# A change to a kernel

A Trainium2 kernel in raw Bass. Each change is traced through the code before it is run; then its result is given, and at the end why.

## The inputs

From the reference program:

~~~python
D_MODEL = 1024
BATCH = 1
SEQ = 1024
DEPTH = 1
DEC_BATCH = 8
DEC_SEQ = 4
PAST_LEN = 256
PAGE_SIZE = 128
MIX_WIDTH = D_MODEL
M_HEADS = 4
M_HEAD_DIM = MIX_WIDTH // 2 // M_HEADS
M_WIDTH = M_HEADS * M_HEAD_DIM
M_CHUNK = 64
A_HEADS = 8
A_HEAD_DIM = (MIX_WIDTH - M_WIDTH) // A_HEADS
A_WIDTH = A_HEADS * A_HEAD_DIM
IDX_HEADS = 8
IDX_DIM = 64
TOPK_MAX = 256
Q_BLOCK = 128
ROPE_THETA = 500000.0
ROT_FRACTION = 4
D_FF = -(-8 * D_MODEL // (3 * 256)) * 256
ALPHA = (2 * DEPTH) ** 0.25
BETA = (8 * DEPTH) ** -0.25
LN_EPS = 1e-5
IN_SPLITS = (M_WIDTH, M_WIDTH, M_WIDTH, M_WIDTH, M_HEADS, M_HEADS,
             A_WIDTH, A_WIDTH, A_WIDTH,
             IDX_HEADS * IDX_DIM, IDX_DIM, IDX_HEADS)
IN_DIM = sum(IN_SPLITS)
kernel_name = "hymba_mlstm_dsa_deepnorm_step"
_drawn_inputs = setup_inputs
def setup_inputs(seed: int = 0) -> dict:
    key = jax.random.key(seed)
    ks = jax.random.split(key, 24)
    n_pages = PAST_LEN // PAGE_SIZE
    n_used = DEC_BATCH * n_pages
    n_pool = n_used + n_used // 4
    nrm = lambda k, shape, scale: jax.random.normal(k, shape, jnp.float32) * scale
    f_bias = jnp.linspace(3.0, 6.0, M_HEADS, dtype=jnp.float32)
    b_gate = jnp.concatenate([nrm(ks[10], (DEPTH, M_HEADS), 0.1),
                              f_bias[None, :] + nrm(ks[11], (DEPTH, M_HEADS), 0.1)], axis=-1)
    return {
        "x_prompt": nrm(ks[0], (BATCH, SEQ, D_MODEL), 1.0),
        "x_sample": nrm(ks[1], (DEC_BATCH, DEC_SEQ, D_MODEL), 1.0),
        "cache_k": nrm(ks[2], (DEPTH, n_pool, PAGE_SIZE, A_HEADS, A_HEAD_DIM), 1.0),
        "cache_v": nrm(ks[3], (DEPTH, n_pool, PAGE_SIZE, A_HEADS, A_HEAD_DIM), 1.0),
        "cache_kidx": nrm(ks[4], (DEPTH, n_pool, PAGE_SIZE, IDX_DIM), 1.0),
        "state_C": nrm(ks[5], (DEPTH, DEC_BATCH, M_HEADS, M_HEAD_DIM, M_HEAD_DIM), 0.1),
        "state_n": nrm(ks[6], (DEPTH, DEC_BATCH, M_HEADS, M_HEAD_DIM), 0.1),
        "state_m": nrm(ks[7], (DEPTH, DEC_BATCH, M_HEADS), 1.0),
        "page_table": jax.random.permutation(ks[8], n_pool)[:n_used].reshape(DEC_BATCH, n_pages).astype(jnp.int32),
        "w_in": nrm(ks[9], (DEPTH, D_MODEL, IN_DIM), D_MODEL ** -0.5),
        "b_gate": b_gate,
        "w_out": nrm(ks[12], (DEPTH, MIX_WIDTH, D_MODEL), MIX_WIDTH ** -0.5 * BETA),
        "ln1_g": 1.0 + nrm(ks[13], (DEPTH, D_MODEL), 0.05),
        "ln1_b": nrm(ks[14], (DEPTH, D_MODEL), 0.02),
        "w_gate": nrm(ks[15], (DEPTH, D_MODEL, D_FF), D_MODEL ** -0.5),
        "w_up": nrm(ks[16], (DEPTH, D_MODEL, D_FF), D_MODEL ** -0.5),
        "w_down": nrm(ks[17], (DEPTH, D_FF, D_MODEL), D_FF ** -0.5 * BETA),
        "ln2_g": 1.0 + nrm(ks[18], (DEPTH, D_MODEL), 0.05),
        "ln2_b": nrm(ks[19], (DEPTH, D_MODEL), 0.02),
    }
def setup_inputs(seed=0):
    import zlib
    import numpy as np
    out = dict(_drawn_inputs(seed))
    spreads = {}
    factors = {'ln1_b': 2.748, 'ln2_b': 2.846}
    for name, (base, spread) in spreads.items():
        noise = np.random.default_rng([zlib.crc32(name.encode()), seed]).standard_normal(out[name].shape)
        drawn = base * np.exp(spread * noise) if base else spread * noise
        out[name] = __import__('jax').numpy.asarray(drawn.astype(out[name].dtype))
    for name, factor in factors.items():
        out[name] = (out[name] * factor).astype(out[name].dtype)
    return out
~~~

## The kernel

This version passes the check below. Parts that the changes do not touch are left out, as marked.

~~~python
import concourse.bass as bass
from concourse import mybir
from contextlib import ExitStack
F32 = mybir.dt.float32
F32R = mybir.dt.float32r
I32 = mybir.dt.int32
ALU = mybir.AluOpType
ACT = mybir.ActivationFunctionType
P = 128
D = 1024
KD = D // P
SEQ = 1024
# ... lines 13 to 15 left out
TILES = SEQ // P + 1
LAST = TILES - 1
CH = T // 3
MH = 4
AH, AD = 8, 64
AW = AH * AD
# ... lines 22 to 32 left out
IDX_D = 64
NSM = IDX_D + AH
# ... lines 35 to 42 left out
def build(nc, x_prompt, x_sample, cache_k, cache_v, cache_kidx, state_C, state_n, state_m, page_table,
# ... lines 44 to 49 left out
    with ctx:
# ... lines 51 to 63 left out
        ident, causal, causal_t, ones = (sq[:, c, :] for c in range(4))
# ... lines 65 to 72 left out
        iw = take(TILES * AH).rearrange("p (i h) -> p i h", h=AH)
# ... lines 74 to 83 left out
        qT = mixT[:, 4:8, :]
# ... lines 85 to 96 left out
        widths = [(i + 1) * P for i in range(TILES - 1)]
        score_flat = take(sum(widths[FIRST_SPARSE:]), "scores")
        score_at = top[0] - sum(widths[FIRST_SPARSE:])
        score, at = {}, 0
        for i in range(FIRST_SPARSE, TILES - 1):
            score[i] = score_flat[:, at:at + widths[i]]
            at += widths[i]
# ... lines 104 to 106 left out
        ropet = take(AH // 2 * 32)
# ... lines 108 to 131 left out
        PS = [ctx.enter_context(nc.psum_tensor(f"bank{i}", [P, 512], F32)) for i in range(8)]
        square_in = sem("square_in")
        const_in = sem("const_in")
        x_in = [sem(f"x_in{s}") for s in range(3)]
        x_low = sem("x_low")
        w_in_s, w_hi, w_lo = sem("w_in"), sem("w_hi"), sem("w_lo")
        wsm_in, wsm_hi, wsm_lo = sem("wsm_in"), sem("wsm_hi"), sem("wsm_lo")
        fstored = [sem(f"fstored{s}") for s in range(FST)]
        kix_in = sem("kix_in")
        wcol_in = sem("wcol_in")
        filled, freed = sem("filled"), sem("freed")
        roped, rope_step = sem("roped"), sem("rope_step")
        stored = [sem(f"stored{s}") for s in range(STG)]
        scored = sem("scored")
        causal_done = sem("causal_done")
        topk_step, topk_turn = sem("topk_step"), sem("topk_turn")
        zeroed = sem("zeroed")
        wsel_done = sem("wsel_done")
        masks_done = sem("masks_done")
        big = ["iq", "ak", "aq", "av", "mv", "mk", "mq", "mo"]
        col = dict(iq=IQ, ak=AK, aq=AQ, av=AV, mv=MV, mk=MK, mq=MQ, mo=MO)
        units = [(g, u) for g in big for u in range(2)]
        unit_no = {unit: n for n, unit in enumerate(units)}
        jobs = [("xT", i, j) for i in range(TILES) for j in range(2)]
        def tm_jobs(g, u, turned):
            out = []
            for i in range(TILES):
                out.append(("tm", g, u, i))
                if turned and i >= 2:
                    out.append(("tr", g, u, i - 2))
            return out + ([("tr", g, u, TILES - 2), ("tr", g, u, TILES - 1)] if turned else [])
        jobs += tm_jobs("iq", 0, True) + tm_jobs("iq", 1, True)
        jobs += [("ikf", c) for c in range(3)] + tm_jobs("ik", 0, True)
        for i in range(FIRST_SPARSE, TILES - 1):
            jobs += [("idx", i, h, c) for h in range(AH) for c in range(-(-widths[i] // 512))]
        jobs += [("kxT", q) for q in range(4)] + [("idxd", g) for g in range(2)] + [("scd",)]
        for g in ("ak", "aq", "av", "mv"):
            jobs += tm_jobs(g, 0, g in ("ak", "aq")) + tm_jobs(g, 1, g in ("ak", "aq"))
        jobs += [("gate", w, c) for w in range(2) for c in range(3)]
        for g in ("mk", "mq", "mo"):
            jobs += [("fm", g, m, c) for m in range(4) for c in range(3)]
        pos = {job: n for n, job in enumerate(jobs)}
        fm_no = {job: n for n, job in enumerate(j for j in jobs if j[0] == "fm")}
        unit_end = {}
        for n, j in enumerate(jobs):
            if j[0] == "tm" and j[1] != "ik":
                unit_end[unit_no[j[1], j[2]]] = n
            elif j[0] == "fm":
                unit_end[unit_no[j[1], j[2] // 2]] = n
        staged = [j for j in jobs if j[0] == "tm"]
        stage_no = {j: s for s, j in enumerate(staged)}
        rope_jobs = [j for j in staged if j[1] in ("iq", "ik", "ak", "aq")]
        rope_no = {j: r for r, j in enumerate(rope_jobs)}
        store_jobs = [j for j in staged if j[1] in ("ik", "ak", "av", "mv")]
        store_no, seen = {}, [0] * STG
        for j in store_jobs:
            seen[stage_no[j] % STG] += 1
            store_no[j] = seen[stage_no[j] % STG]
        idx_jobs = [j for j in jobs if j[0] == "idx"]
        idx_no = {j: r for r, j in enumerate(idx_jobs)}
        turned_into = dict(iq=iqT, ik=kiT, ak=kT, aq=qT)
        def tile_cols(i):
            return slice(i * P, i * P + rows(i))
        n_sparse = LAST - FIRST_SPARSE
        top[0] = work1
        masked = take(2 * SEQ).rearrange("p (s n) -> p s n", s=2)
        probT = take(2 * SEQ).rearrange("p (s j n) -> p s j n", s=2, j=LAST)
        att_out = take(2 * AW).rearrange("p (s n) -> p s n", s=2)
        kraw_at = top[0]
        kraw = take(2 * PAGES * AW).rearrange("p (s j n) -> p s j n", s=2, j=PAGES)
        prob_s = take(SC_W)
        probT_s = take(3 * P).rearrange("p (j n) -> p j n", n=P)
        negmax = take(4)
        rowsum = take(2 * AH).rearrange("p (s h) -> p s h", s=2)
        rinv = take(2 * AH).rearrange("p (s h) -> p s h", s=2)
        vpage = [flat[:, 0:4 * PAGES * AW].rearrange("p (b j n) -> p b j n", b=4, j=PAGES)
                 for flat in (score_flat, kT_flat)]
        kpT = masked.rearrange("p s n -> p (s n)")[:, 0:2 * 4 * PAST].rearrange("p (s q n) -> p s q n", s=2, q=4)
        kT_new = put("kT_new", stage_at + 1568, 4 * SMP).rearrange("p (q n) -> p q n", q=4)
        dense01 = stage_flat[:, 0:3 * P]
        steps2 = [(i, h) for i in range(LAST) for h in range(AH)]
        N2 = len(steps2)
# ... lines 214 to 219 stand in the diff
            return dense01[:, 0:P] if i == 0 else dense01[:, P:3 * P]
        v_loaded = sem("v_loaded")
        dense_ready = sem("dense_ready")
        att_scores, att_masked, att_exp = sem("att_scores"), sem("att_masked"), sem("att_exp")
        att_turned, att_left, att_right = sem("att_turned"), sem("att_left"), sem("att_right")
        att_values, att_scaled, att_oT, att_put = sem("att_values"), sem("att_scaled"), sem("att_oT"), sem("att_put")
        neg_step = sem("neg_step")
        turned_before = [0] * (N2 + 1)
        for n, (i, h) in enumerate(steps2):
            turned_before[n + 1] = turned_before[n] + 1 + (widths[i] > 512)
        def pe_attention(pe):
            pe.wait_ge(freed, len(jobs))
# ... lines 232 to 242 stand in the diff
                i, h = steps2[n]
                pe.wait_ge(att_exp, n + 1)
                for c in range(-(-widths[i] // 512)):
                    if c == 0 and n >= 1:
                        pe.wait_ge(att_left, n)
                    if c == 1 and wide[n] >= 1:
# ... lines 249 to 255 stand in the diff
                if n == 0:
                    pe.wait_ge(v_loaded, 16 * TILES)
                pe.wait_ge(att_left, n + 1)
                if wide[n + 1] > wide[n]:
                    pe.wait_ge(att_right, wide[n + 1])
                if h == 0 and i:
                    pe.wait_ge(att_scaled, i)
                for j in range(i + 1):
                    mm = pe.matmul(PS[6][:, h * AD:(h + 1) * AD], probT[:, n % 2, j, :],
                                   v_tm[:, j, h * AD:(h + 1) * AD], start=(j == 0), stop=(j == i))
                mm.then_inc(att_values, 1)
            def out_turn(i):
                pe.wait_ge(att_scaled, i + 1)
                if i:
                    pe.wait_ge(att_put, i)
# ... lines 271 to 285 stand in the diff
            dve.memset(dense01[:, P:2 * P], 0.0).then_inc(dense_ready, 1)
            dve.tensor_copy(dense01[:, 0:P], causal).then_inc(dense_ready, 1)
            dve.tensor_copy(dense01[:, 2 * P:3 * P], causal).then_inc(dense_ready, 1)
# ... lines 289 to 305 stand in the diff
                    dve.wait_ge(neg_step, base + nc_)
                    if nc_ == 2:
                        dve.scalar_tensor_tensor(out=m8[:, 2:3], in0=m8[:, 0:1], scalar=1.0, in1=m8[:, 1:2],
                                                 op0=ALU.mult, op1=ALU.max).then_inc(neg_step, 1)
                    else:
                        dve.tensor_copy(m8[:, 2:3], m8[:, 0:1]).then_inc(neg_step, 1)
# ... lines 312 to 327 stand in the diff
                        dve.wait_ge(att_oT, i - 1)
                    dve.tensor_tensor(att_out[:, i % 2, :].rearrange("p (h n) -> p h n", h=AH),
                                      PS[6][:, :].rearrange("p (h n) -> p h n", h=AH),
# ... lines 331 to 355 stand in the diff
        def sp_attention(sp):
            sp.wait_ge(filled, len(jobs))
            for i in range(TILES):
                r = rows(i)
                src = v_prompt[0, 0, i * P:(i + 1) * P].rearrange("t h n -> t (h n)") if i < LAST else \
                    v_sample[0].rearrange("b t h n -> (b t) (h n)")
                sp.dma_start(v_tm[0:r, i, :], src).then_inc(v_loaded, 16)
            sp.dma_start(m_prev[0:MH, LAST:LAST + NB], state_m[0].rearrange("b h -> h b"),
                         allow_slow_non_contiguous=True).then_inc(m_in, 16)
            for i in range(TILES):
                sp.dma_start(mv_tm[0:rows(i), i, :], mv_dram[i * P:i * P + rows(i), :]).then_inc(mv_loaded, 16)
            for n, dst in enumerate((mkT, mixT[:, 0:4, :], moT)):
                sp.dma_start(dst, fm_dram[n].rearrange("m p t -> p m t")).then_inc(fm_loaded, 16)
        kpage_in = [sem(f"kpage_in{s}") for s in range(2)]
        vpage_in = [sem(f"vpage_in{g}") for g in range(2)]
        mv_loaded, fm_loaded = sem("mv_loaded"), sem("fm_loaded")
        smp_kT, smp_kput = sem("smp_kT"), sem("smp_kput")
        smp_mask, smp_scores, smp_exp, smp_norm = sem("smp_mask"), sem("smp_scores"), sem("smp_exp"), sem("smp_norm")
        smp_turned, smp_put, smp_values, smp_out = sem("smp_turned"), sem("smp_put"), sem("smp_values"), sem("smp_out")
        smp_step = sem("smp_step")
        def load_page(sp, cache, b, j, dst, done):
            page = sp.value_load(ptab[0:1, b * PAGES + j:b * PAGES + j + 1], min_val=0, max_val=cache.shape[1] - 1)
            sp.dma_start(dst, cache[0, bass.ds(page, 1)].rearrange("a p h n -> (a p) (h n)")).then_inc(done, 16)
        def load_keys(sp, b):
            if b >= 2:
                sp.wait_ge(smp_kT, 2 * (b - 1))
            for j in range(PAGES):
                load_page(sp, cache_k, b, j, kraw[:, b % 2, j, :], kpage_in[b % 2])
        def sp_samples(sp):
            for b in range(NB):
                if b < 4:
                    words = (b + 1) * PAGES * AW
                    i = min(i for i in score if sum(widths[FIRST_SPARSE:i + 1]) >= words)
                    sp.wait_ge(att_masked, AH * (i + 1))
                elif b == 4:
                    sp.wait_ge(att_scores, N2)
                for j in range(PAGES):
                    load_page(sp, cache_v, b, j, vpage[b // 4][:, b % 4, j, :], vpage_in[b // 4])
                if b >= 3 and b - 1 < NB:
                    load_keys(sp, b - 1)
            load_keys(sp, NB - 1)
        def pe_samples(pe):
            pe.wait_ge(att_masked, N2)
            pe.wait_ge(att_left, N2)
            pe.wait_ge(att_right, wide[N2])
            pe.wait_ge(att_put, LAST)
            for g in range(2):
                S = PS[4 + g]
                pe.wait_ge(masks_done, n_sparse + 1)
                pe.matmul(S[:, 0:SC_W], expand[:, g, :], scd[0:SMP, :], start=True, stop=False, skip_group_check=True)
                for b4 in range(4):
                    b = 4 * g + b4
                    pe.wait_ge(kpage_in[b % 2], 16 * PAGES * (b // 2 + 1))
                    for j in range(PAGES):
                        n = PAGES * b + j
                        if n >= 2:
                            pe.wait_ge(smp_kput, n - 1)
                        for q in range(4):
                            mm = pe.transpose(PS[n % 2][:, q * P:(q + 1) * P], kraw[:, b % 2, j, q * P:(q + 1) * P], ident)
                        mm.then_inc(smp_kT, 1)
                    pe.wait_ge(smp_kput, PAGES * (b + 1))
                    o = S[32 * b4:32 * b4 + 32]
                    for q in range(4):
                        pe.matmul(o[:, 0:PAST], qbd[:, q, b, :], kpT[:, b % 2, q, :], start=False, stop=False,
                                  skip_group_check=True, tile_position=(0, 32 * b4))
                    for q in range(4):
                        mm = pe.matmul(o[:, PAST:SC_W], qbd[:, q, b, :], kT_new[:, q, :], start=False, stop=(q == 3),
                                       skip_group_check=True, tile_position=(0, 32 * b4))
                    mm.then_inc(smp_scores, 1)
                pe.wait_ge(smp_norm, g + 1)
                if g:
                    pe.wait_ge(smp_put, g)
                for j in range(PAGES):
                    pe.transpose(PS[2][:, j * P:(j + 1) * P], prob_s[:, j * P:(j + 1) * P], ident)
                pe.transpose(PS[2][0:SMP, PAGES * P:3 * P], prob_s[:, PAST:SC_W], ident).then_inc(smp_turned, 1)
                pe.wait_ge(smp_put, g + 1)
                pe.wait_ge(vpage_in[g], 16 * PAGES * 4)
                for b4 in range(4):
                    for q in range(4):
                        o = PS[6 + g][:, (4 * b4 + q) * SMP:(4 * b4 + q + 1) * SMP]
# ... lines 436 to 440 left out
        def act_samples(act):
            act.wait_ge(att_turned, turned_before[N2])
            for g in range(2):
# ... lines 444 to 453 left out
                act.activation(prob_s, PS[4 + g][:, 0:SC_W], ACT.Exp, bias=negmax[:, 2:3], scale=float(AD ** -0.5),
                               accum_out=negmax[:, 3:4]).then_inc(smp_exp, 1)
# ... lines 456 to 460 left out
        def dve_samples(dve):
            for g in range(2):
# ... lines 463 to 467 left out
                dve.tensor_scalar(negmax[:, 2:3], m8[:, 0:1], -(AD ** -0.5), None, ALU.mult).then_inc(smp_mask, 1)
                dve.wait_ge(smp_exp, g + 1)
                dve.reciprocal(m8[:, 1:2], negmax[:, 3:4]).then_inc(smp_step, 1)
# ... lines 471 to 473 left out
                for h in range(AH):
                    lo = 64 * (h % 2)
                    src = PS[6 + g][lo:lo + 64, :].rearrange("p (b q n) -> p b q n", b=4, q=4)
                    c = dve.tensor_copy(qT[lo:lo + 64, h // 2, SEQ + 16 * g:SEQ + 16 * g + 16]
# ... lines 478 to 487 left out
        for word in (kT_at, work0):
            sets.append([put(f"spread_{word}_{r}", word + r * T, T) for r in range(3)])
# ... lines 490 to 587 left out
        def act_rows(act):
            act.wait_ge(row_step, 1)
            act.activation(m_row, b_row, ACT.Exp, scale=-1.0).then_inc(row_act, 1)
            act.wait_ge(row_act, 1)
            act.activation(b_row, m_row, ACT.Ln, bias=log_one[0:MH, :]).then_inc(row_act, 1)
# ... lines 593 to 597 left out
        def pe_columns(pe):
# ... lines 599 to 604 left out
            for c in range(CK):
                pe.transpose(PS[3][0:rows(c), c * MH:(c + 1) * MH], a_row[:, tile_cols(c)], ident[0:MH, 0:MH])
            pe.transpose(PS[3][:, 64:64 + NB * MH], n_rows[0:NB * MH, :], ident[0:NB * MH, 0:NB * MH])\
                .then_inc(a_turned, 1)
            pe.wait_ge(a_put, 1)
        def pe_mlstm(pe):
# ... lines 611 to 617 left out
            def scores(h, s):
                w = 3 * h + s
                if w:
                    pe.wait_ge(st_done, w)
                    pe.wait_ge(kw_done, w)
                for i, c in enumerate(range(4 * s, min(4 * s + 4, CK))):
                    r = rows(c)
                    pe.matmul(PS[2][0:r, i * P:i * P + r], mkT[:, h, tile_cols(c)], mixT[:, h, tile_cols(c)],
                              start=True, stop=True)
                    mm = pe.transpose(PS[3][0:r, i * P:(i + 1) * P], mkT[:, h, tile_cols(c)], ident)
                mm.then_inc(st_ps, 1)
# ... lines 629 to 646 left out
            def outputs(h, s):
# ... lines 648 to 654 left out
                if s < 2:
# ... lines 656 to 658 left out
                    for i in range(4):
                        c = 4 * s + i
                        o, q = slice(i * P, (i + 1) * P), qg[:, h % 2, tile_cols(c)]
                        pe.matmul(num[:, o], mv_tm[:, c, hs_], st[:, tile_cols(c)], start=True, stop=(c == 0),
# ... lines 663 to 686 left out
            scores(0, 0)
            for h in range(MH):
# ... lines 689 to 691 left out
                scores(h, 1)
# ... lines 693 to 696 left out
                scores(h, 2)
# ... lines 698 to 701 left out
                if more:
                    scores(h + 1, 0)
# ... lines 704 to 707 left out
            pe.transpose(PS[0][0:NB * MH + MH, 0:P], n_all, ident).then_inc(n_back, 1)
        def act_mlstm(act):
            def spread(h, part):
# ... lines 711 to 714 left out
                for c in range(3):
                    n = 9 * h + 3 * part + c
                    act.wait_ge(bc_filled, n + 1)
                    act.activation(sets[h % 2][part][:, c * CH:(c + 1) * CH], PS[n % 2][:, 0:CH],
                                   (ACT.Copy, ACT.Exp, ACT.Exp)[part], scale=(1.0, 1.0, -1.0)[part]).then_inc(bc_freed, 1)
            def weights(h):
                wt = sets[h % 2][0]
                act.wait_ge(wt_arg, h + 1)
                for c in range(CK):
                    r = rows(c)
                    e = act.activation(wt[0:r, tile_cols(c)], wt[0:r, tile_cols(c)], ACT.Exp, bias=acol[0:r, c, h:h + 1])
                e.then_inc(wt_exp, 1)
                act.wait_ge(wt_exp, h + 1)
            def keys(h, s):
# ... lines 729 to 733 left out
                if s < 2:
                    for i in range(4):
                        c = 4 * s + i
                        e = act.activation(kw[:, c, :], PS[3][:, i * P:(i + 1) * P], ACT.Copy,
                                           scale=wt[:, (c + 1) * P - 1:(c + 1) * P])
                else:
                    for b in range(NB):
                        t = SEQ + NT * b + NT - 1
                        e = act.activation(kw_smp[0:SMP, b, :], PS[3][0:SMP, 0:P], ACT.Copy, scale=wt[0:SMP, t:t + 1])
# ... lines 743 to 881 left out
        gain, bias_ = (put(f"norm_{n}", HS0 + 4 * T + r * D, D) for r, n in enumerate(("gain", "bias")))
# ... lines 883 to 920 left out
        def pe_out(pe):
# ... lines 922 to 935 left out
            def turn(j, u):
                pe.wait_ge(y_put, j * 6 + (6 + 3 * u + 3))
                for g in range(3):
                    pe.wait_ge(added, j * 6 + (3 * u + g + 1))
                    for i in range(4 * g, min(4 * g + 4, TILES)):
                        mm = pe.transpose(PS[6 + (3 * u + g) % 2][0:rows(i), (i % 4) * P:(i % 4 + 1) * P],
                                          o_y[:, u, tile_cols(i)], ident)
                    mm.then_inc(turned, 1)
            product(0, 0, True)
            with pe.Fori(0, MD // 2 - 1) as j:
                product(j, 1)
                turn(j, 0)
                product(j + 1, 0)
                turn(j, 1)
            product(MD // 2 - 1, 1)
            turn(MD // 2 - 1, 0)
            turn(MD // 2 - 1, 1)
# ... lines 953 to 976 left out
        def dve_out(dve):
# ... lines 978 to 982 left out
            def add(j, u):
                for g in range(3):
# ... lines 985 to 992 left out
                    dve.scalar_tensor_tensor(out=x, in0=x, scalar=float(ALPHA), in1=y, op0=ALU.mult, op1=ALU.add)\
# ... lines 994 to 1020 left out
        def dve_x1(dve):
# ... lines 1022 to 1030 left out
            dve.tensor_scalar(rstd, moments[:, :, 1], float(EPS), None, ALU.add).then_inc(nm["var_in"], 1)
# ... lines 1032 to 1034 left out
            for i in range(TILES + 2):
# ... lines 1036 to 1040 left out
                if i >= 2:
                    for g in range(2):
                        n = 2 * (i - 2) + g
                        dve.wait_ge(nm["nput"], n + 1)
                        x = y_acc[:, 4 * g:4 * g + 4, tile_cols(i - 2)]
                        hi, lo = (xs[:, s, 4 * g:4 * g + 4, tile_cols(i - 2)] for s in range(2))
                        dve.tensor_copy(hi, x).then_inc(x1_hi, 1)
                        dve.wait_ge(x1_hi, n + 1)
                        dve.tensor_tensor(lo, x, hi.bitcast(F32), ALU.subtract).then_inc(x1_lo, 1)
# ... lines 1050 to 1052 left out
        def pe_x1(pe, n):
# ... lines 1054 to 1059 left out
            for k in range(4):
                mm = pe.transpose(PS[6 + n % 2][:, k * P:k * P + r], x_tm[0:r, i, (4 * g + k) * P:(4 * g + k + 1) * P],
                                  ident[0:r, 0:r])
            mm.then_inc(nm["nT"], 1)
        def act_x1(act):
            nm = norms["first"]
            act.wait_ge(nm["gb_in"], 32)
            for n in range(2 * TILES):
                i, g = divmod(n, 2)
                act.wait_ge(nm["nT"], n + 1)
                for k in range(4):
                    m = 4 * g + k
                    a = act.activation(y_acc[:, m, tile_cols(i)], PS[6 + n % 2][:, k * P:k * P + rows(i)], ACT.Identity,
                                       bias=bias_col[:, m:m + 1], scale=gain_col[:, m:m + 1])
                a.then_inc(nm["nput"], 1)
        def sp_ffn(sp):
            wg = w_gate[0].rearrange("(k p) n -> p k n", p=P)
            wu = w_up[0].rearrange("(k p) n -> p k n", p=P)
            wd = w_down[0].rearrange("(m p) n -> p m n", p=P)
# ... lines 1079 to 1084 left out
            with sp.Fori(0, GROUPS - 1) as g:
                gate(g, 1)
                sp.wait_ge(wd_lo, g + 1)
                sp.dma_start(wdraw, wd[:, bass.ds(g * 2, 2), :]).then_inc(wd_in, 16)
# ... lines 1089 to 1091 left out
            sp.dma_start(wdraw, wd[:, 2 * (GROUPS - 1):2 * GROUPS, :]).then_inc(wd_in, 16)
# ... lines 1093 to 1167 left out
        def dve_ffn(dve):
# ... lines 1169 to 1191 left out
            dve.tensor_scalar(y_acc, y_acc, float(ALPHA), None, ALU.mult).then_inc(x1_scaled, 1)
# ... lines 1193 to 1218 left out
        def pe_y(pe):
# ... lines 1220 to 1222 left out
            def turn(c):
                pe.wait_ge(d_added, 3 * MD * FIRST_D + (2 + MD * (c + 1)))
                for n in range(2 * BATCHES[c].start, 2 * BATCHES[c].stop):
                    i, g = divmod(n, 2)
                    if n >= 4:
                        pe.wait_ge(nm["nput"], n - 3)
                    for k in range(4):
                        mm = pe.transpose(PS[n % 4][0:rows(i), k * P:(k + 1) * P], y_acc[:, 4 * g + k, tile_cols(i)], ident)
                    mm.then_inc(nm["nT"], 1)
            for c in range(3):
                for d in range(MD):
                    pe_down(pe, FIRST_D, 0, MD * c + d, d, c)
                    if d == 2 and c:
                        turn(c - 1)
            turn(2)
        def act_y(act):
            nm = norms["second"]
            def centre(tiles):
                act.wait_ge(nm["shift"], tiles.stop)
                for i in tiles:
                    r = rows(i)
                    act.activation(y_tm[0:r, i, :], y_tm[0:r, i, :], ACT.Identity, bias=moments[0:r, i, 0:1],
                                   scale=rstd[0:r, i:i + 1]).then_inc(nm["centred"], 1)
# ... lines 1246 to 1255 left out
        def dve_y(dve):
# ... lines 1257 to 1259 left out
            def stat(c):
# ... lines 1261 to 1276 left out
                dve.tensor_scalar(rstd[:, t], moments[:, t, 1], float(EPS), None, ALU.add).then_inc(nm["var_in"], 1)
# ... lines 1278 to 1284 left out
            def scale(c):
# ... lines 1286 to 1290 left out
            for c in range(3):
# ... lines 1292 to 1295 left out
                if c:
                    scale(c - 1)
            stat(2)
            scale(2)
# ... lines 1300 to 1462 left out
        def _(pe):
            pe.wait_ge(square_in, 16)
            for n, job in enumerate(jobs):
# ... lines 1466 to 1471 left out
                if kind == "xT":
# ... lines 1473 to 1476 left out
                    for k in range(4):
                        mm = pe.transpose(bank[:, k * P:k * P + r], xin[0:r, i % 3, (4 * j + k) * P:(4 * j + k + 1) * P],
                                          ident[0:r, 0:r])
                elif kind == "tm":
                    _, g, u, i = job
                    if g == "ik":
                        pe.wait_ge(freed, pos["ikf", 2] + 1)
                        mm = pe.transpose(bank[0:rows(i), 0:NSM], kiT[0:NSM, tile_cols(i)], ident[0:NSM, 0:NSM])
                    else:
# ... lines 1486 to 1488 left out
                        for k in range(KD):
                            for a, b in PARTS:
                                mm = pe.matmul(bank[0:rows(i), 0:HALF], xs1[:, a, k, tile_cols(i)], w[:, b, k, :],
# ... lines 1492 to 1501 left out
                elif kind == "tr":
# ... lines 1503 to 1506 left out
                    for k in range(1 if g == "ik" else 2):
                        mm = pe.transpose(bank[:, k * P:k * P + r], stage[0:r, s, k * P:(k + 1) * P], ident[0:r, 0:r])
                elif kind == "idx":
                    _, i, h, c = job
                    wd = min(512, widths[i] - 512 * c)
                    if h == 0 and c == 0:
                        pe.wait_ge(freed, pos["tr", "ik", 0, i] + 1)
                    lo = 64 * (h % 2)
                    mm = pe.matmul(bank[:, 0:wd], iqT[lo:lo + 64, h // 2, tile_cols(i)],
                                   kiT[lo:lo + 64, 512 * c:512 * c + wd], start=True, stop=True)
                elif kind == "kxT":
# ... lines 1518 to 1520 left out
                    for j in range(4):
                        mm = pe.transpose(bank[:, j * P:(j + 1) * P], kix[:, 4 * q + j, :], ident)
# ... lines 1523 to 1561 left out
        def _(act):
# ... lines 1563 to 1568 left out
            for n in range(2, len(units)):
                high_before.setdefault(unit_end[n - 2] + 1, []).append(n)
            for n, job in enumerate(jobs):
# ... lines 1572 to 1591 left out
                if kind == "xT":
                    _, i, j = job
                    out = act.activation(xs1[:, 0, 4 * j:4 * j + 4, tile_cols(i)],
                                         bank[:, :].rearrange("p (k n) -> p k n", k=4)[:, :, 0:rows(i)], ACT.Copy)
                elif kind == "tm":
                    _, g, u, i = job
                    r, st = rows(i), stage[:, stage_no[job] % STG, :]
                    if g == "ik":
                        act.activation(iw[0:r, i, :], bank[0:r, IDX_D:NSM], ACT.Copy,
                                       scale=float(AH ** -0.5 * IDX_D ** -0.5))
# ... lines 1602 to 1608 left out
                elif kind == "tr":
                    _, g, u, i = job
                    r = rows(i)
                    if g == "ik":
                        out = act.activation(kiT[:, tile_cols(i)], bank[:, 0:r], ACT.Copy)
                    else:
# ... lines 1615 to 1618 left out
                        if i == LAST and g in ("iq", "aq"):
                            act.wait_ge(zeroed, 1)
                            for h in range(4 * u, 4 * u + 4):
                                lo, k = 64 * (h % 2), h // 2 - 2 * u
                                act.activation(
                                    qbd[lo:lo + 64, h // 2, :, NT * h:NT * h + NT],
                                    bank[lo:lo + 64, k * P:k * P + SMP].rearrange("p (b t) -> p b t", b=NB), ACT.Copy)
                        out = act.activation(turned_into[g][:, 2 * u:2 * u + 2, tile_cols(i)],
                                             bank[:, 0:HALF].rearrange("p (k n) -> p k n", k=2)[:, :, 0:r], ACT.Copy)
                elif kind == "idx":
                    _, i, h, c = job
                    wd = min(512, widths[i] - 512 * c)
                    out = act.activation(relu[:, idx_no[job] % 4, 0:wd], bank[:, 0:wd], ACT.Relu)
# ... lines 1632 to 1641 left out
                elif kind == "fm":
# ... lines 1643 to 1646 left out
                    out = act.activation(fstage[:, f % FST, :], bank[:, 0:CH],
                                         ACT.Sigmoid if g == "mo" else ACT.Copy,
                                         scale=float(P ** -0.5) if g == "mk" else 1.0)
                elif kind == "gate":
# ... lines 1651 to 1653 left out
                    out = act.activation(gates[0:MH, w, c * CH:(c + 1) * CH], bank[0:MH, 0:CH], ACT.Identity,
                                         bias=gate_b[0:MH, w:w + 1])
# ... lines 1656 to 1658 left out
        def _(pool):
# ... lines 1660 to 1662 left out
            def rope_tile(job):
                nonlocal steps
                _, g, u, i = job
                r, hn = rows(i), 2 if g == "ik" else AH // 2
                s = stage[0:r, stage_no[job] % STG, 0:hn * AD].rearrange("p (h n) -> p h n", h=hn)
# ... lines 1668 to 1679 left out
            def low(n):
                pool.wait_ge(w_hi, n + 1)
                hi, lo = wsplit[n % 2][:, 0], wsplit[n % 2][:, 1]
                pool.tensor_tensor(lo, wraw[n >= 4], hi.bitcast(F32), ALU.subtract).then_inc(w_lo, 1)
# ... lines 1684 to 1701 left out
        def _(dve):
            for n in range(2 * TILES):
                i, j = divmod(n, 2)
                dve.wait_ge(freed, n + 1)
                hi, lo = (xs1[:, s, 4 * j:4 * j + 4, tile_cols(i)] for s in range(2))
                dve.tensor_tensor(lo, PS[n % RING][:, :].rearrange("p (k n) -> p k n", k=4)[:, :, 0:rows(i)],
# ... lines 1708 to 1710 left out
            for job in idx_jobs:
                _, i, h, c = job
                r = idx_no[job]
                wd = min(512, widths[i] - 512 * c)
                cols = slice(512 * c, 512 * c + wd)
                dve.wait_ge(freed, pos[job] + 1)
                src = relu[:, r % 4, 0:wd]
# ... lines 1718 to 1724 left out
                if h == AH - 1 and 512 * c + wd == widths[i]:
                    dve.wait_ge(scored, r + 1)
                    diag = score[i][:, widths[i] - P:widths[i]]
# ... lines 1728 to 1767 left out
_OUTS = [(1, SEQ, D), (NB, NT, D), (1, 1, SEQ, AH, AD), (1, 1, SEQ, AH, AD), (1, 1, SEQ, IDX_D),
         (1, 1, MH, P, P), (1, 1, MH, P), (1, 1, MH),
         (1, NB, NT, AH, AD), (1, NB, NT, AH, AD), (1, NB, NT, IDX_D), (1, NB, MH, P, P), (1, NB, MH, P), (1, NB, MH)]
_SCRATCH = [(T, 512), (SMP, AH), (3, MH, P, T)]
def shape_constants():
# ... lines 1773 to 1783 left out
    half = AD // 4 // 2
# ... lines 1785 to 1802 left out
def kernel(**inputs):
# ... lines 1804 to 1811 left out
    for name, a in given:
        arrays[f"in_{name}_dram"] = a
        args.append(nc.dram_tensor(f"in_{name}_dram", a.shape, _mybir.dt.from_np(a.dtype), kind="ExternalInput").ap())
    for i, shape in enumerate(_OUTS):
        args.append(nc.dram_tensor(f"out_{i}_dram", shape, F32, kind="ExternalOutput").ap())
    for i, shape in enumerate(_SCRATCH):
        args.append(nc.dram_tensor(f"scratch_{i}_dram", shape, F32, kind="Internal").ap())
# ... lines 1819 to 1821 left out
~~~

## The check

Each version is built for the chip and then run in the instruction-level simulator with its race detector on. The run must end, and the outputs must be finite and agree with the reference within bounds. A version can fail by a data race, a semaphore race, a deadlock, NaN or inf, wrong values, a read of memory that it has not written, or a refusal by the build. The simulator fills memory that was never written with NaN and refuses most reads of bytes that still belong to an earlier tile.

## Change 1, to the kernel above

~~~diff
--- before.py
+++ after.py
@@ -214,6 +214,19 @@
         wide = [0] * (N2 + 1)
         for n, (i, h) in enumerate(steps2):
             wide[n + 1] = wide[n] + (widths[i] > 512)
+        NARROW = sum(widths[i] <= 512 for i, h in steps2)
+        schedule, t = [], 0
+        for n in range(N2 + 1):
+            if n < N2:
+                schedule.append(("scores", n))
+            while t <= (n - (3 if n < NARROW else 1) if n < N2 else N2 + 1):
+                schedule.append(("turn", t))
+                t += 1
+        def scores_bank(n, c):
+            return PS[n % 4] if n < NARROW else PS[2 * (n % 2) + c]
+        def weights_slot(n):
+            return masked.rearrange("p s n -> p (s n)")[:, 512 * (n % 4):512 * (n % 4) + 512] if n < NARROW \
+                else masked[:, n % 2, :]
         def mask_of(i):
             if i >= FIRST_SPARSE:
                 return score[i]
@@ -232,11 +245,12 @@
             def scores(n):
                 i, h = steps2[n]
                 lo = 64 * (h % 2)
-                if n >= 2:
-                    pe.wait_ge(att_masked, n - 1)
+                before = n - 3 if n < NARROW else n - 1
+                if before > 0:
+                    pe.wait_ge(att_masked, before)
                 for c in range(-(-widths[i] // 512)):
                     wd = min(512, widths[i] - 512 * c)
-                    mm = pe.matmul(PS[2 * (n % 2) + c][:, 0:wd], qT[lo:lo + 64, h // 2, tile_cols(i)],
+                    mm = pe.matmul(scores_bank(n, c)[:, 0:wd], qT[lo:lo + 64, h // 2, tile_cols(i)],
                                    kT[lo:lo + 64, h // 2, 512 * c:512 * c + wd], start=True, stop=True)
                 mm.then_inc(att_scores, 1)
             def turn(n):
@@ -249,7 +263,7 @@
                         pe.wait_ge(att_right, wide[n])
                     for j in range(4 * c, min(4 * c + 4, i + 1)):
                         mm = pe.transpose(PS[4 + c][:, (j % 4) * P:(j % 4 + 1) * P],
-                                          masked[:, n % 2, j * P:(j + 1) * P], ident)
+                                          weights_slot(n)[:, j * P:(j + 1) * P], ident)
                     mm.then_inc(att_turned, 1)
             def values(n):
                 i, h = steps2[n]
@@ -271,15 +285,16 @@
                 for k in range(4):
                     mm = pe.transpose(PS[7][:, k * P:(k + 1) * P], att_out[:, i % 2, k * P:(k + 1) * P], ident)
                 mm.then_inc(att_oT, 1)
-            for n in range(N2 + 3):
+            for what, n in schedule:
+                if what == "scores":
+                    scores(n)
+                    continue
                 if n < N2:
-                    scores(n)
+                    turn(n)
+                if n >= 2 and steps2[n - 2][1] == AH - 1:
+                    out_turn(steps2[n - 2][0])
                 if 1 <= n <= N2:
-                    turn(n - 1)
-                if n >= 3 and steps2[n - 3][1] == AH - 1:
-                    out_turn(steps2[n - 3][0])
-                if 2 <= n < N2 + 2:
-                    values(n - 2)
+                    values(n - 1)
         def dve_attention(dve):
             for s in range(STG):
                 dve.wait_ge(stored[s], 16 * seen[s])
@@ -289,17 +304,19 @@
             dve.tensor_copy(kT_new, kT[:, :, SEQ:T]).then_inc(dense_ready, 1)
             dve.wait_ge(dense_ready, 4)
             dve.wait_ge(masks_done, n_sparse + 1)
-            for n in range(N2 + 3):
-                if n < N2:
+            for what, n in schedule:
+                if what == "scores":
                     i, h = steps2[n]
                     dve.wait_ge(att_scores, n + 1)
+                    before = n - 3 if n < NARROW else n - 1
+                    if before > 0:
+                        dve.wait_ge(att_turned, turned_before[before])
                     if n >= 2:
-                        dve.wait_ge(att_turned, turned_before[n - 1])
                         dve.wait_ge(att_exp, n - 1)
                     nc_ = -(-widths[i] // 512)
                     for c in range(nc_):
                         wd = min(512, widths[i] - 512 * c)
-                        dve.tensor_tensor_reduce(masked[:, n % 2, 512 * c:512 * c + wd], PS[2 * (n % 2) + c][:, 0:wd],
+                        dve.tensor_tensor_reduce(weights_slot(n)[:, 512 * c:512 * c + wd], scores_bank(n, c)[:, 0:wd],
                                                  mask_of(i)[:, 512 * c:512 * c + wd], 1.0, -3e38, ALU.add, ALU.max,
                                                  m8[:, c:c + 1]).then_inc(neg_step, 1)
                     base = sum(-(-widths[a] // 512) + 1 for a, _ in steps2[:n])
@@ -312,16 +329,17 @@
                     dve.wait_ge(neg_step, base + nc_ + 1)
                     dve.tensor_scalar(negmax[:, n % 2:n % 2 + 1], m8[:, 2:3], -(AD ** -0.5), None, ALU.mult)\
                         .then_inc(att_masked, 1)
-                if 1 <= n <= N2 and wide[n] > wide[n - 1]:
-                    i, h = steps2[n - 1]
-                    dve.wait_ge(att_turned, turned_before[n])
-                    if n >= 3:
-                        dve.wait_ge(att_values, n - 2)
-                    dve.tensor_copy(probT[:, (n - 1) % 2, 4:i + 1, :],
+                    continue
+                if n < N2 and wide[n + 1] > wide[n]:
+                    i, h = steps2[n]
+                    dve.wait_ge(att_turned, turned_before[n + 1])
+                    if n >= 2:
+                        dve.wait_ge(att_values, n - 1)
+                    dve.tensor_copy(probT[:, n % 2, 4:i + 1, :],
                                     PS[5][:, 0:(i - 3) * P].rearrange("p (j n) -> p j n", n=P)).then_inc(att_right, 1)
-                if n >= 2 and n < N2 + 2 and steps2[n - 2][1] == AH - 1:
-                    i = steps2[n - 2][0]
-                    dve.wait_ge(att_values, n - 1)
+                if 1 <= n <= N2 and steps2[n - 1][1] == AH - 1:
+                    i = steps2[n - 1][0]
+                    dve.wait_ge(att_values, n)
                     dve.reciprocal(rinv[:, i % 2, :], rowsum[:, i % 2, :]).then_inc(dense_ready, 1)
                     dve.wait_ge(dense_ready, 5 + i)
                     if i >= 2:
@@ -331,25 +349,26 @@
                                       rinv[:, i % 2, :].unsqueeze(2).to_broadcast([P, AH, AD]), ALU.mult)\
                         .then_inc(att_scaled, 1)
         def act_attention(act):
-            for n in range(N2 + 3):
-                if n < N2:
+            for what, n in schedule:
+                if what == "scores":
                     i, h = steps2[n]
                     act.wait_ge(att_masked, n + 1)
                     if h == 0 and i >= 2:
                         act.wait_ge(att_scaled, i - 1)
-                    act.activation(masked[:, n % 2, 0:widths[i]], masked[:, n % 2, 0:widths[i]], ACT.Exp,
-                                   bias=negmax[:, n % 2:n % 2 + 1], scale=float(AD ** -0.5),
+                    x = weights_slot(n)[:, 0:widths[i]]
+                    act.activation(x, x, ACT.Exp, bias=negmax[:, n % 2:n % 2 + 1], scale=float(AD ** -0.5),
                                    accum_out=rowsum[:, i % 2, h:h + 1]).then_inc(att_exp, 1)
-                if 1 <= n <= N2:
-                    i, h = steps2[n - 1]
+                    continue
+                if n < N2:
+                    i, h = steps2[n]
                     k = min(4, i + 1)
-                    act.wait_ge(att_turned, turned_before[n - 1] + 1)
-                    if n >= 3:
-                        act.wait_ge(att_values, n - 2)
-                    act.activation(probT[:, (n - 1) % 2, 0:k, :],
+                    act.wait_ge(att_turned, turned_before[n] + 1)
+                    if n >= 2:
+                        act.wait_ge(att_values, n - 1)
+                    act.activation(probT[:, n % 2, 0:k, :],
                                    PS[4][:, 0:k * P].rearrange("p (j n) -> p j n", n=P), ACT.Copy).then_inc(att_left, 1)
-                if n >= 3 and steps2[n - 3][1] == AH - 1:
-                    i = steps2[n - 3][0]
+                if n >= 2 and steps2[n - 2][1] == AH - 1:
+                    i = steps2[n - 2][0]
                     act.wait_ge(att_oT, i + 1)
                     act.activation(qT[:, :, tile_cols(i)], PS[7][:, :].rearrange("p (k n) -> p k n", k=4), ACT.Copy)\
                         .then_inc(att_put, 1)
~~~

### Trace

1. The diff in order.
   - New names: `NARROW`, `schedule`, `scores_bank`, `weights_slot`. These touch banks PS[0..3] and the 2048 words of `masked`.
   - PE `scores`: wait on `att_masked` becomes n-3 (narrow) or n-1 (wide), and the bank comes from `scores_bank`.
   - PE `turn`: source is `weights_slot(n)`.
   - PE main loop walks `schedule`. Turn, `out_turn` and `values` indices are shifted down by one.
   - DVE loop: `att_turned` wait uses `before`, `tensor_tensor_reduce` uses the new slot and bank, and the `att_right` copy and `att_scaled` block are shifted.
   - ACT loop: exp on `weights_slot`, with the `att_left` and `att_put` blocks shifted.

2. Constants. SEQ=1024 and P=128 give TILES=9 and LAST=8. `steps2` holds 8 tiles times 8 heads, so N2=64. `widths[i]` is at most 512 for i=0..3, so NARROW=32, and `wide[n]` is 0 up to n=32. `turned_before[k]` equals k for k up to 32.

3. The schedule by hand.
   - n=0,1,2: scores only, since t<=-1 at n=2.
   - n=3: scores 3, turn 0.
   - n=16: scores 16, turn 13.
   - n=31: scores 31, turn 28.
   - n=32: the limit becomes n-1=31, so scores 32, then turns 29, 30, 31.
   - n=33: scores 33, turn 32. n=63: scores 63, turn 62.
   - n=64: turns 63, 64, 65.

   All three engines walk this same list, so each has scores 32 ahead of turns 29 to 31.

4. Do narrow score banks get overwritten early? PE `scores(n)` waits `att_masked` >= n-3, so steps 0..n-4 have been reduced, and bank n%4 was last used by step n-4. For n=4 the wait is 1, which covers step 0. At n=32 banks 0 and 1 belonged to steps 28 and 29, and the wait is 31, which covers steps 0..30. At n=33 banks 2 and 3 belonged to steps 30 and 31, and the wait is 32. The banks are ordered by `pe.wait_ge(att_masked, before)`.

5. Do the weight slots hold? Narrow slots are words 512*(n%4) to +512, with maximum end 2048, the size of `masked`. DVE step n waits `att_turned` >= turned_before[n-3], so turn n-4 has finished reading that slot. Its exp is covered by `att_exp` >= n-1. At n=32 the slot is words 0..1023, last held by steps 28 and 29, and the wait is turned_before[31]=31, which includes turns 29 and 30. The data is safe if that wait can be met.

6. The smaller shared buffers in the narrow phase.
   - `negmax` column n%2: DVE waits `att_exp` >= n-1, so exp n-2 has read it.
   - `probT` slot n%2: ACT turn n waits `att_values` >= n-1, so values n-2 is done.
   - PS[4]: PE turn n waits `att_left` >= n, so copy n-1 has left it.
   - `rowsum`: ACT at step 16 waits `att_scaled` >= 1. DVE supplies it in turn 8, which stands right after scores 11 in its list and so before scores 16.

   Each is closed by its quoted wait.

7. Output handling for tile 0. PE turn 8 runs `values(7)`, making `att_values`=8. DVE turn 8 waits exactly 8 and then increments `att_scaled`. PE turn 9 calls `out_turn(0)`, which waits `att_scaled` >= 1, then `values(8)` with h=0, i=1, which also waits 1. ACT turn 9 waits `att_oT` >= 1. No circle arises here.

8. Does the narrow steady state move? Take n=16. DVE scores 16 waits `att_turned` >= 13, so PE turn 12, which stands after PE scores 15. PE turn 12 waits `att_left` >= 12, so ACT turn 11, which stands after ACT scores 14. That needs `att_masked` >= 15 from DVE scores 14, already behind DVE. It moves.

9. Does the change-over at n=32 move? The `before` rule switches to n-1 at the same item at which three turns are still owed.
   - DVE at scores 32: `dve.wait_ge(att_turned, turned_before[before])` with before=31 needs 31. That means PE turns 0..30 complete.
   - PE: after scores 32 (its `att_masked` >= 31 is met by DVE step 30), turn 29 waits `att_exp` >= 30 and `att_left` >= 29. ACT turn 28 gave the 29th. It increments `att_turned` to 30, and `values(28)` needs `att_left` >= 29, also met.
   - PE turn 30: `if c == 0 and n >= 1: pe.wait_ge(att_left, n)` needs 30. That is ACT turn 29.
   - ACT: after turn 28 its next item is scores 32, with `act.wait_ge(att_masked, n + 1)` = 33. Turn 29 lies behind it in the ACT program.
   - `att_masked` reaches 33 only from the `tensor_scalar` at the end of DVE scores 32.

   The chain is DVE scores 32 → PE turn 30 → ACT turn 29 → ACT scores 32 → DVE scores 32.

10. Can another instruction supply one of the counts? `att_left` has its printed increment only in the ACT turn branch. By scores 32 ACT has passed turns 0..28, so it stands at 29. `att_turned` stands at 30 after PE turn 29. `att_masked` stands at 32 after DVE step 31. Required are 30, 31 and 33. A wait holds up the later instructions of its own engine's stream, and the three streams advance independently only through semaphores, as the Trainium skill's architecture overview says. The circle does not depend on timing.

11. Would the wide phase work by itself? At n=34 DVE waits turned_before[33]=34, so PE turn 32, both halves. It stands after PE scores 33 and needs `att_left` >= 32, given by ACT turn 31, which precedes ACT scores 33. That phase moves, so only the switch is stuck.

12. Legality. `tensor_tensor_reduce` still has one PSUM input and one SBUF mask. The transposes read 128-column pieces of SBUF, and narrow widths of at most 512 words fit a bank. No new allocation or undefined name appears.

13. Weighing. Steps 4 to 8 show the narrow steps properly ordered, so no race is expected before step 32. Step 9 gives a wait cycle among DVE, PE and ACT on every schedule. The forecast is a hang at the narrow-to-wide change-over, with counters at `att_left`=29, `att_turned`=30, `att_masked`=32.

Verdict before the run: it deadlocks (chance of passing: 2 in 100).

### Result

The version deadlocked.

~~~text
DeadlockException: Deadlock detected!
simulate(): machine quiescent with 30 timeline(s) still parked — deadlock:
  Core 0: DVE waits for PE, PE waits for ACT, ACT waits for DVE.
  The program has branches, so an instruction said to be still to come may never run.
  Core 0: DVE is stuck at I-13443 (EventSemaphore, just before kernel.py:319): att_turned (Sem144) is 30 and must be >= 31. PE I-5639 (Matmult, kernel.py:265)
~~~

## Trying a fix

Step 9 found this fault. DVE's `att_turned` at 30, needing 31, is scores 32 awaiting PE turn 30; PE and ACT close the printed circle. The cure is to put turns 29 and 30 ahead of scores 32 in `schedule`; releasing them at item 31 keeps every wait.

~~~diff
--- before.py
+++ after.py
@@ -220,5 +220,5 @@
             if n < N2:
                 schedule.append(("scores", n))
-            while t <= (n - (3 if n < NARROW else 1) if n < N2 else N2 + 1):
+            while t <= (n - (3 if n < NARROW - 1 else 1) if n < N2 else N2 + 1):
                 schedule.append(("turn", t))
                 t += 1
~~~

Item 31 now releases turns 28, 29 and 30, so ACT turn 29 and PE turn 30 precede scores 32 and `att_turned` can reach 31. Turn 31 follows scores 32, matching the wide rule. No slot, bank or wait changes. The remaining risk is a fault in the wide steps or the sample phase, which the hang kept from running; the waits recounted for steps 32 to 34 and the final turns close. Chance of passing: 91 in 100.

The patched version passed the check.

The run confirms that with turns 29 and 30 ahead of scores 32 every wait is met through the wide and sample phases; the patched version was not run on a chip. The patch cures the fault by putting scores 32 behind turns 29 and 30 in the list of each engine. Another place is DVE's `before` at n=32: the slots reused were last held by steps 28 and 29, so a count of 30 would do; no run tested that. PE turn 29 supplies that count even when it stands after scores 32; while DVE's wait asks for 31, ACT turn 29 must precede scores 32, because PE turn 30 needs its `att_left`.

## Why change 1 failed

A wait can be met only if the items that supply its count can be reached without passing the wait itself. The rule comes from the code: three in-order streams whose waits form a circle. A chip would hang too (not run); the Trainium skill's guide to debugging hangs names an unsatisfiable set of semaphore waits as a cause. In the starting kernel DVE waited `turned_before[n - 1]`, and each turn n-1 came directly after scores n, so the turns asked for always stood earlier in the order.

The trace in hindsight. The forecast was right, and by the real cause. Step 9 decided it. Recounted: NARROW=32, turns owed at the switch 29 to 31, `turned_before[31]`=31, `turned_before[33]`=34, all as the trace has them. Of step 13's counters, `att_turned` is in the message; `att_left`=29 and `att_masked`=32 follow from the code and are not printed there. The result bears out step 10, that nothing else supplies the missing counts. Steps 4 to 7 and 11, on bank and slot reuse and the wide phase, are supported by the patched version's pass in the simulator, which says nothing about the chip.

To carry over. When a software pipeline changes its depth partway, list each engine's items at the change-over and check that every count the new wait rule asks for can be reached without any engine first needing something that stands behind that wait. Placing the supplying items earlier in a shared list is one way to secure this; an item placed later will also do if nothing on its path depends on the wait.
